# A change to a kernel

A Trainium2 kernel in Tile for eight cores. Each change is traced through the code before it is run; then its result is given, and at the end why.

## The inputs

From the reference program:

~~~python
D_MODEL = 1024
BATCH = 1
SEQ = 128
DEPTH = 1
DEC_BATCH = 1
DEC_SEQ = 512
PAST_LEN = 128
GRID_W = 64
EPS = 1e-6
POOL_WIDTH = 256
POOL_GROUPS = 4
POOL_WINDOWS = (2, 4, 8, 16)
HYENA_WIDTH = 256
HYENA_BANDS = 16
HYENA_EMB = 1 + 2 * HYENA_BANDS
HYENA_FFN = 64
SCONV_WIDTH = 256
NA_HEADS = 8
NA_HEAD_DIM = 64
NA_WIDTH = NA_HEADS * NA_HEAD_DIM
NA_ROWS = 8
NA_COLS = 16
QBLK_COLS = 16
KBLK_COLS = 32
CTX_QBLK = 128
N_BRANCH = 4
IN_WIDTH = POOL_WIDTH + 3 * HYENA_WIDTH + 3 * SCONV_WIDTH + 3 * NA_WIDTH
MOE_GROUPS = 4
MOE_EXPERTS_PER_GROUP = 8
MOE_TOP_K = 2
MOE_D_FF = 256
kernel_name = 'hybrid_dit_step'
~~~

The reference program's inputs, by name, type and shape, before any split over the cores:

~~~text
x_prompt: bfloat16 [1, 128, 1024]
x_sample: bfloat16 [1, 512, 1024]
cache_k: bfloat16 [1, 1, 128, 8, 64]
cache_v: bfloat16 [1, 1, 128, 8, 64]
c: bfloat16 [1, 1024]
c_ctx: bfloat16 [1024]
w_ada: bfloat16 [1, 1024, 6144]
b_ada: bfloat16 [1, 6144]
norm_mix: bfloat16 [1, 1024]
w_in: bfloat16 [1, 1024, 3328]
w_gate: bfloat16 [1, 1024, 4096]
b_gate: bfloat16 [1, 4096]
pool_w: bfloat16 [1, 4, 64, 64]
pool_scale: bfloat16 [1, 256]
hyena_conv: bfloat16 [1, 3, 768]
hyena_f1: bfloat16 [1, 33, 64]
hyena_fb1: bfloat16 [1, 64]
hyena_f2: bfloat16 [1, 64, 64]
hyena_fb2: bfloat16 [1, 64]
hyena_f3: bfloat16 [1, 64, 256]
hyena_freq: bfloat16 [1, 64]
hyena_decay: bfloat16 [1, 256]
hyena_bias: bfloat16 [1, 256]
sconv_w: bfloat16 [1, 3, 256]
na_rpb: bfloat16 [1, 8, 15, 31]
w_br_a: bfloat16 [1, 256, 1024]
w_br_b: bfloat16 [1, 256, 1024]
w_br_c: bfloat16 [1, 256, 1024]
w_br_d: bfloat16 [1, 512, 1024]
w_out: bfloat16 [1, 1024, 1024]
norm_ffn: bfloat16 [1, 1024]
w_route_group: bfloat16 [1, 1024, 4]
b_route_group: bfloat16 [1, 4]
w_route_exp: bfloat16 [1, 4, 1024, 8]
b_route_exp: bfloat16 [1, 4, 8]
w_e_gate: bfloat16 [1, 4, 8, 1024, 256]
w_e_up: bfloat16 [1, 4, 8, 1024, 256]
w_e_down: bfloat16 [1, 4, 8, 256, 1024]
norm_final: bfloat16 [1024]
~~~

## The kernel

This version passes the check below. Parts that the changes do not touch are left out, as marked.

~~~python
import numpy as np
import ml_dtypes
from concourse import mybir, bass
BF = mybir.dt.bfloat16
F32 = mybir.dt.float32
I32 = mybir.dt.int32
AF = mybir.ActivationFunctionType
ALU = mybir.AluOpType
AX = mybir.AxisListType
ALLC = ("core_a", "core_b", "hbm")
GRP = [list(range(8))]
EPS = 1e-6
NTOK = 640
SHIFTS = (0, -8, -8, -16)
def input_shard_spec():
    return {
        "cache_k": (None, None, None, ALLC, None),
        "cache_v": (None, None, None, ALLC, None),
        "na_rpb": (None, ALLC, None, None),
        "pool_w": (None, ("core_a", "core_b"), None, "hbm"),
        "pool_scale": (None, ALLC),
        "hyena_f3": (None, None, ALLC),
        "hyena_decay": (None, ALLC),
        "hyena_bias": (None, ALLC),
        "sconv_w": (None, None, ALLC),
        "w_br_a": (None, None, ALLC),
        "w_br_b": (None, None, ALLC),
        "w_br_c": (None, None, ALLC),
        "w_br_d": (None, None, ALLC),
        "w_e_gate": (None, ("core_a", "core_b"), "hbm", None, None),
        "w_e_up": (None, ("core_a", "core_b"), "hbm", None, None),
        "w_e_down": (None, ("core_a", "core_b"), "hbm", None, None),
    }
def _bf(a):
    return np.ascontiguousarray(a).astype(ml_dtypes.bfloat16)
def _dft(L):
    n = 3 * L // 2
    half = n // 2
    k = np.arange(half) + 0.5
    t = np.arange(L)
    ang = 2 * np.pi * np.outer(t, k) / n
    fwd = np.concatenate([np.cos(ang), np.sin(ang)], axis=1)
    ang2 = 2 * np.pi * np.outer(k, t + L // 2) / n
    inv = np.concatenate([np.cos(ang2), np.sin(ang2)], axis=0) * (2.0 / n)
    return fwd, inv
def _ztab(L):
    t = np.arange(L, dtype=np.float64)
    w = (2.0 * np.pi / L) * t
    bands = np.linspace(1e-4, 15, 16)
    return np.concatenate([(t / (L - 1))[:, None], np.cos(w[:, None] * bands), -np.sin(w[:, None] * bands)], axis=-1)
def _consts():
    c = {}
    ident = np.eye(128)
    tri = np.zeros((128, 80))
    for p in range(80):
        tri[:p, p] = 1.0
    ones = np.ones((128, 128))
    iota = np.tile(np.arange(128)[None, :], (128, 1))
    fold = np.zeros((128, 144))
    fold[np.arange(128), 64 + np.arange(128) % 16] = 1.0
    c["misc"] = _bf(np.concatenate([ident, tri, ones, iota, fold], axis=1))
    fs, gs = _dft(512)
    fp, gpp = _dft(128)
    c["fs"] = _bf(fs.reshape(4, 128, 768).transpose(1, 0, 2).reshape(128, -1))
    c["gs"] = _bf(gs.reshape(6, 128, 512).transpose(1, 0, 2).reshape(128, -1))
    gpt = np.zeros((128, 2, 128))
    gpt[:96] = gpp.reshape(2, 96, 128).transpose(1, 0, 2)
    c["fgp"] = _bf(np.concatenate([fp, gpt.reshape(128, 256)], axis=1))
    c["zt"] = np.ascontiguousarray(np.concatenate([_ztab(128), _ztab(512)], axis=0).T).astype(np.float32)
    dist = np.zeros((128, 5))
    dist[:, 0] = -np.abs(np.arange(128) - 64) / 64.0
    for j in range(4):
        dist[:, 1 + j] = -np.abs(np.arange(128) + 128 * j - 256) / 256.0
    f32c = np.zeros((128, 8))
    f32c[:, 0:5] = dist
    f32c[:, 5] = 640 + np.arange(128)
    f32c[:, 6] = -0.5
    f32c[:, 7] = -640 - np.arange(128)
    c["f32c"] = f32c.astype(np.float32)
    mask = np.zeros((16, 8, 4, 8, 32), np.float32)
    for n in range(4):
        kcs = 16 * n + SHIFTS[n]
        for i in range(16):
            qc = 16 * n + i
            ws = min(max(qc - 8, 0), 48)
            for j in range(32):
                kc = kcs + j
                if not (ws <= kc < ws + 16):
                    mask[i, :, n, :, j] = -1e30
    c["mask"] = _bf(mask.reshape(128, 1024))
    pa = np.zeros((4, 128, 11, 128))
    for g, win in enumerate((2, 4, 8, 16)):
        def amat(L):
            t = np.arange(L)
            lo = np.clip(t - win // 2, 0, L)
            hi = np.clip(t - win // 2 + win, 0, L)
            a = np.zeros((L, L))
            for x in range(L):
                a[lo[x]:hi[x], x] = 1.0 / (hi[x] - lo[x])
                a[x, x] -= 1.0
            return a
        pa[g, :, 0] = amat(128)
        a = amat(512)
        b = 1
        for j in range(4):
            for k in (j - 1, j, j + 1):
                if 0 <= k < 4:
                    pa[g, :, b] = a[k * 128:(k + 1) * 128, j * 128:(j + 1) * 128]
                    b += 1
    c["pool"] = _bf(pa.reshape(4, 128, 11 * 128))
    vals = np.zeros((80, 8, 4, 5))
    for r in range(8):
        vals[:, r, :, 0] = 80 * r
    vals[:, :, :, 1] = np.arange(80)[:, None, None]
    vals[:, :, :, 4] = 1.0
    c["vals"] = _bf(vals.reshape(80, 160))
    return c
def kernel(tc, ins, outs):
    nc = tc.nc
    sp, ac, gp, ve, pe = nc.sync, nc.scalar, nc.gpsimd, nc.vector, nc.tensor
    C = {k: nc.inline_tensor(v, name="cst_" + k).ap() for k, v in _consts().items()}
    def I(name):
        a = ins[name]
        return a.ap() if hasattr(a, "ap") and callable(a.ap) else a[:]
    pid = nc.sync.partition_id()
    with tc.sbuf_pool(name="sb", bufs=1) as sb, tc.sbuf_pool(name="wk", bufs=2) as wk, \
            tc.psum_pool(name="psa", bufs=4) as psa, tc.psum_pool(name="pst", bufs=2) as pst, \
            tc.psum_pool(name="pss", bufs=2) as pss:
        _body(tc, nc, ins, outs, C, pid, sb, wk, psa, pst, pss)
def _body(tc, nc, ins, outs, C, pid, sb, wk, psa, pst, pss):
    sp, ac, gp, ve, pe = nc.sync, nc.scalar, nc.gpsimd, nc.vector, nc.tensor
    ds = bass.ds
    TAGS = {"wo": "b1", "yx": "b1", "yfa": "b1", "junk2": "b12", "xg2": "b11", "xn2": "b7", "xgt2": "b12", "xgt3": "b13", "xt": "b2", "wgu2": "b2", "hT": "b3", "sel": "b3", "x2": "b11", "wcat": "b16", "wed2": "b16", "x1": "hn0", "kva": "zt", "wad2": "b4", "adb": "b4",
            "ht0": "ht", "ht1": "ht", "hct": "ht", "hr0": "hr", "hr1": "hr", "zt1": "hr", "yt": "hn0", "fs": "b5", "yda": "b5", "weu3": "b5",
            "gs": "b6", "wed3": "b6", "wgt": "b7", "weg3": "b7", "mask": "b8", "h2": "b8", "dhi": "b9", "zrow": "b9",
            "wad1": "b10", "G2": "b10", "y3a": "b11", "prod": "b12", "yf": "b12", "gt": "b13", "mo": "b13",
            "s3": "b14", "nlb": "b9", "hn0": "hn0", "poolc": "b15"}
    def T(shape, dt, name):
        return sb.tile(shape, dt, name=name, tag=TAGS.get(name, name))
    def W(shape, dt, tag, bufs=None):
        return wk.tile(shape, dt, name=tag, tag=tag) if bufs is None else wk.tile(shape, dt, name=tag, tag=tag, bufs=bufs)
    def PA():
        return psa.tile([128, 512], F32, name="pa", tag="pa")
    def PT():
        return pst.tile([128, 1024], BF, name="pt", tag="pt")
    def PS():
        return pss.tile([128, 512], F32, name="psm", tag="psm")
    def act(out, in_, func, **kw):
        return ac.activation(out, in_, func, **kw)
    gate_i = [0]
    def after(ap):
        g = nc.dram_tensor(f"gate{gate_i[0]}", [1, 1], ap.dtype)
        gate_i[0] += 1
        sp.dma_start(out=g.ap(), in_=ap)
    crow = T([26, 128], BF, "crow")
    frow = T([3, 64], BF, "frow")
    misc = T([128, 608], BF, "misc")
    ident = misc[:, 0:128]
    tri = misc[0:80, 128:208]
    ones = misc[:, 208:336]
    iota = misc[:, 336:464]
    fold = misc[:, 464:608]
    wad1 = T([128, 8, 256], BF, "wad1")
    wada = ins["w_ada"][0].rearrange("(k p) e -> p k e", p=128)
    xt = T([128, 5, 1024], BF, "xt")
    xs = ins["x_sample"][0].rearrange("(r c) d -> c r d", c=64)
    f32c = T([128, 8], F32, "f32c")
    win = ins["w_in"][0].rearrange("(k p) e -> p k e", p=128)
    wcat = T([128, 8, 448], BF, "wcat")
    w0, w1, w2, w3 = wcat[:, :, 0:128], wcat[:, :, 128:256], wcat[:, :, 256:352], wcat[:, :, 352:448]
    grp = pid // 2
    prow = T([16, 128], BF, "prow")
    zt = T([33, 640], F32, "zt")
    hf1 = T([33, 64], BF, "hf1")
    hf2 = T([64, 64], BF, "hf2")
    hf3 = T([64, 32], BF, "hf3")
    dec = T([128, 32], BF, "dec")
    wad2 = T([128, 8, 512], BF, "wad2")
    bad2 = T([8, 128], BF, "bad2")
    identf = T([128, 128], F32, "identf")
    rpad = T([16, 64], BF, "rpad")
    rpd = nc.dram_tensor("rpd", [18, 64], BF)
    bias = T([128, 4, 256], BF, "bias")
    mask = T([128, 4, 256], BF, "mask")
    rpe = nc.dram_tensor("rpe", [3, 16, 15, 32], BF)
    ckd = T([128, 128], BF, "ckd")
    cv = T([128, 64], BF, "cv")
    fs = T([128, 4, 768], BF, "fs")
    fgp = T([128, 448], BF, "fgp")
    poolc = T([128, 11, 128], BF, "poolc")
    poolw = T([128, 32], BF, "poolw")
    wgt = T([128, 8, 4, 128], BF, "wgt")
    wgs = ins["w_gate"][0].rearrange("(k p) (b c) -> p k b c", p=128, b=4)
    gs = T([128, 6, 512], BF, "gs")
    hp = T([96, 644], BF, "hp")
    zc = T([32, 644], BF, "zc")
    def bcast(out_ap, in_ap, **kw):
        with tc.collective(replica_groups=GRP, shared_outs=[out_ap], sems=1) as cc:
            (r,) = cc.sems
            inc = cc.remote_dma_broadcast_einops(out_ap, in_ap, remote_sem=r, **kw)
            cc.wait_inc(r, inc, acquire=[out_ap])
    def warm(n):
        pw = PA()
        for i in range(n):
            pe.matmul(pw[:], lhsT=ident, rhs=xt[:, 1, 0:512], start=True, stop=True)
    E = mybir.EngineType
    man = tc.manual_schedule(engines={E.SP, E.PE, E.Activation, E.DVE, E.Pool})
    man.__enter__()
    ve.memset(prow[:], 0.0)
    ac.dma_start(out=crow[0:8, :], in_=ins["c"][0].rearrange("(k p) -> k p", p=128))
    ac.dma_start(out=crow[8:16, :], in_=ins["c_ctx"].ap().rearrange("(k p) -> k p", p=128))
    ac.dma_start(out=crow[18:26, :], in_=ins["norm_mix"][0].rearrange("(k p) -> k p", p=128))
    gp.memset(rpad[:], 0.0)
    gp.dma_start(out=rpad[0:15, 16:47], in_=ins["na_rpb"][0, 0])
    gp.dma_start(out=frow[0:1, :], in_=ins["hyena_freq"].ap())
    gp.dma_start(out=frow[1:2, :], in_=ins["hyena_fb1"].ap())
    gp.dma_start(out=frow[2:3, :], in_=ins["hyena_fb2"].ap())
    gp.dma_start(out=hf1[:], in_=ins["hyena_f1"][0])
    gp.dma_start(out=f32c[:], in_=C["f32c"])
    gp.dma_start(out=rpd[1:17, :], in_=rpad[:])
    gp.dma_start(out=hf2[:], in_=ins["hyena_f2"][0])
    gp.dma_start(out=hf3[:], in_=ins["hyena_f3"][0])
    gp.dma_start(out=dec[:], in_=ins["hyena_decay"][0].partition_broadcast(128))
    sp.dma_start(out=misc[:], in_=C["misc"])
    for j in range(4):
        sp.dma_start(out=xt[:, 1 + j, :], in_=xs[16 * j:16 * j + 16])
    sp.dma_start(out=xt[:, 0, :], in_=ins["x_prompt"][0])
    sp.dma_start(out=crow[16:18, :], in_=ins["b_ada"][0][ds(pid * 256, 256)].rearrange("(j p) -> j p", p=128))
    sp.dma_start(out=wad1[:], in_=wada[:, :, ds(pid * 256, 256)])
    sp.dma_start(out=zt[:], in_=C["zt"])
    sp.dma_start(out=w0[:, :, 0:64], in_=win[:, :, ds(pid * 64 + 1792, 64)])
    sp.dma_start(out=w0[:, :, 64:128], in_=win[:, :, ds(pid * 64 + 2304, 64)])
    MAGIC = 12582912.0
    sil = T([16, 128], BF, "sil")
    act(sil[:], crow[0:16, :], AF.Silu)
    ss = T([128, 6], F32, "ss")
    ve.memset(ss[:, 5:6], 0.0)
    junk = T([128, 1024], BF, "junk")
    junk2 = T([128, 1024], BF, "junk2")
    for j in (1, 3, 0):
        act(junk[:], xt[:, j, :], AF.Square, accum_out=ss[:, j:j + 1])
    pt = PT()
    pe.transpose(pt[:, 0:16], sil[:], ident[0:16, 0:16])
    pe.transpose(pt[:, 16:42], crow[:], ident[0:26, 0:26])
    scT = T([128, 16], BF, "scT")
    prA = T([128, 16], F32, "prA")
    ve.scalar_tensor_tensor(out=junk2[:], in0=xt[:, 2, :], scalar=1.0, in1=xt[:, 2, :], op0=ALU.mult, op1=ALU.mult, accum_out=ss[:, 2:3])
    ve.tensor_copy(out=scT[:], in_=pt[:, 0:16])
    ve.tensor_copy(out=prA[:, 0:10], in_=pt[:, 32:42])
    scv = scT[:].rearrange("p (m k) -> p k m", m=2)
    ve.scalar_tensor_tensor(out=junk2[:], in0=xt[:, 4, :], scalar=1.0, in1=xt[:, 4, :], op0=ALU.mult, op1=ALU.mult, accum_out=ss[:, 4:5])
    pt = PT()
    pe.transpose(pt[0:64, 0:3], frow[:], ident[0:3, 0:3])
    prF = T([64, 3], F32, "prF")
    ve.tensor_copy(out=prF[:], in_=pt[0:64, 0:3])
    hf1f = T([33, 64], F32, "hf1f")
    ve.tensor_copy(out=hf1f[:], in_=hf1[:])
    hf2f = T([64, 64], F32, "hf2f")
    ve.tensor_copy(out=hf2f[:], in_=hf2[:])
    fsc = T([64, 1], F32, "fsc")
    ve.tensor_scalar(out=fsc[:], in0=prF[:, 0:1], scalar1=1.0 / (2 * np.pi), scalar2=None, op0=ALU.mult)
    fbs = T([64, 2], F32, "fbs")
    ve.tensor_mul(out=fbs[:], in0=prF[:, 1:3], in1=fsc[:].to_broadcast([64, 2]))
    msx = T([128, 5], F32, "msx")
    ve.tensor_scalar(out=msx[:], in0=ss[:, 0:5], scalar1=1.0 / 1024, scalar2=EPS, op0=ALU.mult, op1=ALU.add)
    rstd = T([128, 5], F32, "rstd")
    gp.tensor_tensor(out=rstd[:], in0=msx[:], in1=f32c[:, 6:7].to_broadcast([128, 5]), op=ALU.pow)
    rhi = T([128, 5], BF, "rhi")
    ve.tensor_copy(out=rhi[:], in_=rstd[:])
    rhf = T([128, 5], F32, "rhf")
    ve.tensor_copy(out=rhf[:], in_=rhi[:])
    rlo = T([128, 5], F32, "rlo")
    ve.tensor_sub(out=rlo[:], in0=rstd[:], in1=rhf[:])
    dhi = T([128, 5, 128], BF, "dhi")
    dlo = T([128, 5, 128], BF, "dlo")
    warm(10)
    pa = PS()
    for j in range(2):
        for k in range(8):
            pe.matmul(pa[:, 2 * j:2 * j + 2], lhsT=wad1[:, k, j * 128:(j + 1) * 128], rhs=scv[:, k, :], start=(k == 0), stop=(k == 7))
    adm = T([128, 2, 2], F32, "adm")
    for j in range(2):
        ve.tensor_scalar(out=adm[:, j, :], in0=pa[:, 2 * j:2 * j + 2], scalar1=prA[:, j:j + 1], scalar2=None, op0=ALU.add)
    for j in (1, 2, 3, 4, 0):
        ve.tensor_scalar(out=dhi[:, j, :], in0=ident, scalar1=rhf[:, j:j + 1], scalar2=None, op0=ALU.mult)
        ve.tensor_scalar(out=dlo[:, j, :], in0=ident, scalar1=rlo[:, j:j + 1], scalar2=None, op0=ALU.mult)
    adall = T([128, 8, 4], F32, "adall")
    bcast(adall[:], adm[:].rearrange("p j m -> p (j m)"), repeat="R p f -> S p R f")
    adv = adall[:].rearrange("p r (j m) -> p (r j) m", m=2)
    geff = T([128, 8, 2], F32, "geff")
    ve.scalar_tensor_tensor(out=geff[:], in0=adv[:, 8:16, :], scalar=1.0,
                            in1=prA[:, 2:10].unsqueeze(2).to_broadcast([128, 8, 2]), op0=ALU.add, op1=ALU.mult)
    def filt_mm(w, h):
        pS = PA()
        pP = PS()
        pe.matmul(pS[0:64, :], lhsT=w[:], rhs=h[:, 128:640], start=True, stop=True)
        pe.matmul(pP[0:64, 0:128], lhsT=w[:], rhs=h[:, 0:128], start=True, stop=True)
        return pS, pP
    pS1, pP1 = filt_mm(hf1f, zt)
    tt = T([64, 640], F32, "ht0")
    rr = T([64, 640], F32, "hr0")
    hn0 = T([64, 640], F32, "hn0")
    act(tt[:, 128:640], pS1[0:64, :], AF.Identity, scale=fsc[:], bias=fbs[:, 0:1])
    act(tt[:, 0:128], pP1[0:64, 0:128], AF.Identity, scale=fsc[:], bias=fbs[:, 0:1])
    after(adm[0:1, 0, 0:1])
    sp.dma_start(out=w1[:, :, 0:64], in_=win[:, :, ds(pid * 64 + 2816, 64)])
    sp.dma_start(out=w1[:, :, 64:128], in_=win[:, :, ds(grp * 64, 64)])
    for b in range(3):
        sp.dma_start(out=w2[:, :, b * 32:(b + 1) * 32], in_=win[:, :, ds(pid * 32 + 256 + 256 * b, 32)])
    sp.dma_start(out=mask[:].rearrange("p a b -> p (a b)"), in_=C["mask"])
    sp.dma_start(out=prow[0:4, :], in_=ins["b_gate"][0].rearrange("(b c) -> b c", b=4)[:, ds(pid * 128, 128)])
    sp.dma_start(out=prow[4:7, 0:96].rearrange("t (b c) -> t b c", b=3),
                 in_=ins["hyena_conv"][0].rearrange("t (b c) -> t b c", b=3)[:, :, ds(pid * 32, 32)])
    sp.dma_start(out=prow[7:10, 0:32], in_=ins["sconv_w"][0])
    sp.dma_start(out=prow[10:11, 0:32], in_=ins["pool_scale"].ap())
    sp.dma_start(out=prow[11:12, 0:32], in_=ins["hyena_bias"].ap())
    sp.dma_start(out=ckd[:, 0:64], in_=ins["cache_k"][0, 0, :, 0, :])
    sp.dma_start(out=ckd[:, 64:128], in_=ins["cache_k"][0, 0, :, 0, :])
    sp.dma_start(out=cv[:], in_=ins["cache_v"][0, 0, :, 0, :])
    for b in range(3):
        sp.dma_start(out=w3[:, :, b * 32:(b + 1) * 32], in_=win[:, :, ds(pid * 32 + 1024 + 256 * b, 32)])
    for i, sh in enumerate((0, -8, -16)):
        gp.dma_start(out=rpe[i].rearrange("i d j -> d i j"), in_=bass.AP(rpd, 64 + 31 + sh, [[64, 15], [-1, 16], [1, 32]]))
    for n in range(4):
        i = -SHIFTS[n] // 8
        sp.dma_start(out=bias[:, n, :], in_=bass.AP(rpe, i * 7680 + 7 * 32, [[480, 16], [-32, 8], [1, 256]]))
    sp.dma_start(out=fs[:].rearrange("p a b -> p (a b)"), in_=C["fs"])
    sp.dma_start(out=fgp[:], in_=C["fgp"])
    sp.dma_start(out=wgt[:, :, 0, :], in_=wgs[:, :, 0, ds(pid * 128, 128)])
    sp.dma_start(out=gs[:].rearrange("p a b -> p (a b)"), in_=C["gs"])
    sp.dma_start(out=wgt[:, :, 1, :], in_=wgs[:, :, 1, ds(pid * 128, 128)])
    sp.dma_start(out=poolw[0:64, :], in_=ins["pool_w"][0, 0])
    sp.dma_start(out=poolc[:].rearrange("p a b -> p (a b)"), in_=C["pool"][ds(grp, 1)].rearrange("o p f -> (o p) f"))
    for b in range(2, 4):
        sp.dma_start(out=wgt[:, :, b, :], in_=wgs[:, :, b, ds(pid * 128, 128)])
    wbr = []
    for nm, q in (("w_br_a", 2), ("w_br_b", 2), ("w_br_c", 2), ("w_br_d", 4)):
        t = T([128, q, 128], BF, nm + "_t")
        sp.dma_start(out=t[:], in_=ins[nm][0].rearrange("(p q) c -> p q c", q=q))
        wbr.append(t)
    for m_ in range(2):
        sp.dma_start(out=bad2[4 * m_:4 * m_ + 4, :], in_=ins["b_ada"][0][ds(pid * 512 + 2048, 512)].rearrange("(j p) -> j p", p=128))
    gp.tensor_copy(out=identf[:], in_=ident)
    sp.dma_start(out=wad2[:], in_=wada[:, :, ds(pid * 512 + 2048, 512)])
    xo = T([80, 1024], BF, "xo")
    sp.dma_start(out=xo[0:16, :], in_=ins["x_prompt"][0][ds(pid * 16, 16)])
    sp.dma_start(out=xo[16:80, :], in_=ins["x_sample"][0][ds(pid * 64, 64)])
    gp.tensor_scalar(out=rr[:], in0=tt[:], scalar1=MAGIC, scalar2=MAGIC, op0=ALU.add, op1=ALU.subtract)
    gp.tensor_sub(out=tt[:], in0=tt[:], in1=rr[:])
# ... lines 350 to 352 left out
    for k in range(8):
        pa = PA()
# ... lines 355 to 358 left out
        if k % 2 == 0:
            ve.tensor_scalar(out=hT[:, k, 128:640], in0=pa[:], scalar1=geff[:, k, 0:1], scalar2=adv[:, k, 0:1], op0=ALU.mult, op1=ALU.add)
        else:
            act(hT[:, k, 128:640], pa[:], AF.Identity, scale=geff[:, k, 0:1], bias=adv[:, k, 0:1])
    act(hn0[:], tt[:], AF.Sin, scale=6.2831852)
    for kk in range(2):
        pa = PA()
# ... lines 366 to 370 left out
        for k4 in range(4):
            k = kk * 4 + k4
            if kk == 0:
                ve.tensor_scalar(out=hT[:, k, 0:128], in0=pa[:, k4 * 128:(k4 + 1) * 128], scalar1=geff[:, k, 1:2], scalar2=adv[:, k, 1:2], op0=ALU.mult, op1=ALU.add)
            else:
                act(hT[:, k, 0:128], pa[:, k4 * 128:(k4 + 1) * 128], AF.Identity, scale=geff[:, k, 1:2], bias=adv[:, k, 1:2])
    edec = T([128, 5, 32], F32, "edec")
    zrow = T([128, 1024], BF, "zrow")
    yD = nc.dram_tensor("yD", [768, 1024], BF)
    gp.memset(zrow[:], 0.0)
    for j in range(3):
        sp.dma_start(out=yD[j * 128:(j + 1) * 128, :], in_=zrow[:])
    wr = T([128, 4, 8, 8], BF, "wr")
    wrg = T([128, 8, 4], BF, "wrg")
    sp.dma_start(out=wrg[:], in_=ins["w_route_group"][0].rearrange("(p k) g -> p k g", k=8))
    for g in range(4):
        sp.dma_start(out=wr[:, g], in_=ins["w_route_exp"][0, g].rearrange("(p k) e -> p k e", k=8))
    br = T([1, 36], BF, "br")
    sp.dma_start(out=br[:, 0:4], in_=ins["b_route_group"].ap())
    sp.dma_start(out=br[:, 4:36], in_=ins["b_route_exp"][0].flatten().unsqueeze(0))
    vals = T([80, 8, 4, 5], BF, "vals")
    sp.dma_start(out=vals[:].rearrange("p a b c -> p (a b c)"), in_=C["vals"])
    nfb = T([80, 1024], BF, "nfb")
    sp.dma_start(out=nfb[:], in_=ins["norm_ffn"][0].partition_broadcast(80))
# ... lines 395 to 397 left out
        sp.dma_start(out=wo[:, 2 * i:2 * i + 2], in_=wos[:, 2 * i:2 * i + 2])
    weg, weu, wed = [], [], []
    def load_expert(e, part=3):
        if e == 2:
            ab = T([128, 2, 8, 256], BF, "wgu2")
            a, bb = ab[:, 0], ab[:, 1]
        else:
            a = T([128, 8, 256], BF, f"weg{e}")[:]
            bb = T([128, 8, 256], BF, f"weu{e}")[:]
        d = T([128, 2, 1024], BF, f"wed{e}")
        sp.dma_start(out=a, in_=ins["w_e_gate"][0, 0, e].rearrange("(k p) f -> p k f", p=128))
# ... lines 409 to 411 left out
        def rest():
            sp.dma_start(out=bb, in_=ins["w_e_up"][0, 0, e].rearrange("(k p) f -> p k f", p=128))
            sp.dma_start(out=d[:], in_=ins["w_e_down"][0, 0, e].rearrange("(k p) f -> p k f", p=128))
        if part == 3:
            rest()
        return rest
    def proj(wt, m, part="SP", bufs=None):
        pS, pP = bufs or (PA(), PS())
        for k in range(8 if "S" in part else 0):
            pe.matmul(pS[0:m, :], lhsT=wt[:, k, 0:m], rhs=hT[:, k, 128:640], start=(k == 0), stop=(k == 7))
        for k in range(8 if "P" in part else 0):
            pe.matmul(pP[0:m, 0:128], lhsT=wt[:, k, 0:m], rhs=hT[:, k, 0:128], start=(k == 0), stop=(k == 7))
        return pS, pP
    q2 = T([128, 640], BF, "q2")
    k2 = T([128, 640], BF, "k2")
    def qk_out(sl, p):
        ve.tensor_scalar(out=q2[0:64, sl], in0=p[0:64], scalar1=0.125, scalar2=None, op0=ALU.mult)
        ve.scalar_tensor_tensor(out=q2[64:128, sl], in0=p[0:64], scalar=0.125, in1=q2[0:64, sl], op0=ALU.mult, op1=ALU.subtract)
        act(k2[64:128, sl], p[64:128], AF.Copy)
        act(k2[0:64, sl], p[64:128], AF.Copy)
# ... lines 432 to 462 left out
    def S(n):
        pa = PA()
        if n < 0:
            pe.matmul(pa[:, 0:128], lhsT=q2[:, 0:128], rhs=k2[:, 0:128], start=True, stop=True)
        else:
            kcs = 16 * n + SHIFTS[n]
            ql = q2[:, 128 + 128 * n:256 + 128 * n]
            pe.matmul(pa[:, 0:128], lhsT=ql, rhs=ck2[:], start=True, stop=True)
            pe.matmul(pa[:, 128:384], lhsT=ql, rhs=k2[:, 128 + kcs * 8:384 + kcs * 8], start=True, stop=False)
            pe.matmul(pa[:, 128:384], lhsT=ident, rhs=bias[:, n, :].rearrange("p (r j) -> p j r", r=8), start=False, stop=True)
        w = 128 if n < 0 else 384
        nmx = W([128, 1], F32, "nmx", bufs=5)
        ve.tensor_reduce(out=nmx[:], in_=pa[:, 0:w], axis=AX.X, op=ALU.max, negate=True)
        P = W([128, 384], BF, "P", bufs=3)
# ... lines 477 to 479 left out
    def SM(n):
        w, P, sm = st[n]
        rc = W([128, 1], F32, "rc", bufs=5)
        ve.reciprocal(out=rc[:], in_=sm[:])
        ve.tensor_scalar(out=P[:, 0:w], in0=P[:, 0:w], scalar1=rc[:], scalar2=None, op0=ALU.mult)
    def TR(n):
        w, P, sm = st[n]
        ptt = PT()
        for c in range(w // 128):
            pe.transpose(ptt[:, c * 128:(c + 1) * 128], P[:, c * 128:(c + 1) * 128], ident)
        PTt = W([128, 384], BF, "PTt", bufs=3)
        act(PTt[:, 0:w], ptt[:, 0:w], AF.Copy)
        st[n] = PTt
    def PV(n):
        PTt = st[n]
        po = PS()
        if n < 0:
            pe.matmul(po[0:64, 0:128], lhsT=Vt[:, 8, :], rhs=PTt[:, 0:128], start=True, stop=True)
            act(yd[:, 0:128], po[0:64, 0:128], AF.Copy)
            return
        pe.matmul(po[0:64, 0:128], lhsT=cv[:], rhs=PTt[:, 0:128], start=True, stop=False)
        for h in range(2):
            pe.matmul(po[0:64, 0:128], lhsT=Vt[:, 2 * n + h, :], rhs=PTt[:, 128 + h * 128:256 + h * 128], start=False, stop=(h == 1))
        act(yd[:, 128 + 128 * n:256 + 128 * n], po[0:64, 0:128], AF.Copy)
    def tperm(ap):
        return ap.rearrange("p (c r) -> p r c", r=8)
    def tnat(ap):
        return ap.rearrange("p (r c) -> p r c", r=8)
    pS, pP = proj(w2, 96)
    ve.tensor_add(out=bias[:], in0=bias[:], in1=mask[:])
    S(-1)
    S(0)
# ... lines 512 to 545 left out
    def gate_mm(b):
        return (b,) + proj(wgt[:, :, b, :], 128)
    def gate_act(g):
        b, pS, pP = g
        act(gt[:, b, 128:640], pS[:], AF.Tanh, scale=0.5, bias=bg2[:, b:b + 1])
        act(gt[:, b, 0:128], pP[:, 0:128], AF.Tanh, scale=0.5, bias=bg2[:, b:b + 1])
# ... lines 552 to 569 left out
    for j in range(5):
        off = 0 if j == 0 else 130 + (j - 1) * 128
        pe.transpose(pt[:, j * 32:(j + 1) * 32], u[:, off:off + 128], ident[0:32, 0:32])
    ve.tensor_copy(out=un[:], in_=pt[:, 0:160].rearrange("p (a b) -> p a b", a=5))
# ... lines 574 to 594 left out
    pa = PS()
# ... lines 596 to 609 left out
    pa = PA()
# ... lines 611 to 613 left out
    for j in range(4):
        kk = [k for k in (j - 1, j, j + 1) if 0 <= k < 4]
        for i, k in enumerate(kk):
            pe.matmul(pa[0:64, j * 128:(j + 1) * 128], lhsT=pn[:, 1 + k, :], rhs=poolc[:, b, :], start=(i == 0), stop=(i == len(kk) - 1))
            b += 1
# ... lines 619 to 621 left out
    pa = PS()
# ... lines 623 to 645 left out
    pa = PS()
# ... lines 647 to 667 left out
    for (o, uo, p) in ((128, 130, pi1[0:32, :]), (0, 0, pi2[0:32, 0:128])):
        n = 512 if o else 128
        ve.scalar_tensor_tensor(out=yt[:, o:o + n], in0=u[:, uo:uo + n], scalar=prT[0:32, 11:12], in1=p, op0=ALU.mult, op1=ALU.add)
        if o:
            ve.tensor_mul(out=tperm(y3[:, 1, 128:640]), in0=tnat(yt[:, 128:640]), in1=tnat(hc[0:32, 130:642]))
        else:
            ve.tensor_mul(out=y3[:, 1, 0:128], in0=yt[:, 0:128], in1=hc[0:32, 0:128])
    g = gate_mm(2)
# ... lines 676 to 682 left out
    adD = nc.dram_tensor("adD", [2, 8, 512], BF)
    y3a = T([128, 2, 3, 640], BF, "y3a")
    yda = T([128, 4, 640], BF, "yda")
    kva = T([128, 8, 128], BF, "kva")
    with tc.collective(replica_groups=GRP, shared_outs=[y3a[:], yda[:], adD.ap()], sems=3) as cc:
        r1, r2, r3 = cc.sems
        i2 = cc.remote_dma_broadcast_einops(yda[:], yd[:], remote_sem=r2, repeat="R (p q) f -> S (R p) q f", sizes=dict(q=4))
        i1 = cc.remote_dma_broadcast_einops(y3a[:], y3[:], remote_sem=r1, repeat="R (p q) b f -> S (R p) q b f", sizes=dict(q=2))
        i3 = cc.remote_dma_broadcast_einops(adD.ap().rearrange("m r (j f) -> m r j f", j=4), adr[:], remote_sem=r3, repeat="R (m j) f -> S m R j f", sizes=dict(m=2))
        cc.wait_inc(r2, i2, acquire=[yda[:]])
        cc.wait_inc(r1, i1, acquire=[y3a[:]])
        cc.wait_inc(r3, i3, acquire=[adD.ap()])
    adb = T([80, 4, 1024], BF, "adb")
    sp.dma_start(out=adb[0:16].rearrange("p a b -> p (a b)"), in_=adD[1].flatten().partition_broadcast(16))
    sp.dma_start(out=adb[16:80].rearrange("p a b -> p (a b)"), in_=adD[0].flatten().partition_broadcast(64))
    for j in range(3, 6):
        sp.dma_start(out=yD[j * 128:(j + 1) * 128, :], in_=zrow[:])
    mT = T([128, 8, 80], BF, "mT")
    prod = T([128, 4, 640], BF, "prod")
    def br_mm(b, o, n):
        pa = PA()
        nq = 4 if b == 3 else 2
        for q in range(nq):
            rhs = yda[:, q, o:o + n] if b == 3 else y3a[:, q, b, o:o + n]
            pe.matmul(pa[:, 0:n], lhsT=wbr[b][:, q, :], rhs=rhs, start=(q == 0), stop=(q == nq - 1))
        ve.scalar_tensor_tensor(out=prod[:, b, o:o + n], in0=gt[:, b, o:o + n], scalar=1.0, in1=pa[:, 0:n], op0=ALU.add, op1=ALU.mult)
# ... lines 709 to 718 left out
    pa = PA()
# ... lines 720 to 729 left out
    mall = T([128, 8, 80], BF, "mall")
    bcast(mall[:], mT[:], rearrange="R p S t -> S p R t")
    warm2 = PA()
    for i in range(14):
# ... lines 734 to 738 left out
    QS = (slice(0, 512), slice(512, 768), slice(768, 1024))
    for i, sl in enumerate(QS):
        pa = PA()
        w = sl.stop - sl.start
# ... lines 743 to 747 left out
    def rms(name, s2):
        a = T([80, 1], F32, name + "a")
        ve.tensor_reduce(out=a[:], in_=s2, axis=AX.X, op=ALU.add)
        cq = T([80, 1], F32, name + "c")
        gp.tensor_tensor(out=cq[:], in0=a[:], in1=f32c[0:80, 6:7], op=ALU.pow)
        return cq
    rs2 = rms("r2", ss2[:])
    h2 = T([80, 1024], BF, "h2")
# ... lines 756 to 765 left out
    hD = nc.dram_tensor("hD", [640, 1024], BF)
    cmb = T([80, 32], F32, "cmb")
    cma = T([80, 8, 4], F32, "cma")
    with tc.collective(replica_groups=GRP, shared_outs=[hD.ap(), cma[:], kva[:]], sems=3) as cc:
        r1, r2, r4 = cc.sems
        i1 = cc.remote_dma_broadcast_einops(hD.ap(), h2[:], remote_sem=r1, repeat="R p f -> S (R p) f")
        pl = PS()
        for k in range(8):
# ... lines 774 to 776 left out
        lg = T([80, 36], F32, "lg")
        ve.tensor_copy(out=lg[:], in_=pl[0:80, 0:36])
        ngm = T([80, 1], F32, "ngm")
        ve.tensor_reduce(out=ngm[:], in_=lg[:, 0:4], axis=AX.X, op=ALU.max, negate=True)
        ge = T([80, 4], F32, "ge")
        gsum = T([80, 1], F32, "gsum")
        act(ge[:], lg[:, 0:4], AF.Exp, bias=ngm[:], accum_out=gsum[:])
        gm = T([80, 4], F32, "gm")
        ve.tensor_scalar(out=gm[:], in0=lg[:, 0:4], scalar1=ngm[:], scalar2=0.0, op0=ALU.add, op1=ALU.is_lt)
        elm = T([80, 32], F32, "elm")
        ve.scalar_tensor_tensor(out=elm[:].rearrange("p (g e) -> p g e", g=4), in0=gm[:].unsqueeze(2).to_broadcast([80, 4, 8]), scalar=-1e30,
                                in1=lg[:, 4:36].rearrange("p (g e) -> p g e", g=4), op0=ALU.mult, op1=ALU.add)
        m8 = T([80, 8], F32, "m8")
        ve.max(out=m8[:], in_=elm[:])
        nm1 = T([80, 1], F32, "nm1")
        ve.tensor_scalar(out=nm1[:], in0=m8[:, 0:1], scalar1=-1.0, scalar2=None, op0=ALU.mult)
        ee = T([80, 32], F32, "ee")
        e2 = T([80, 1], F32, "e2")
        act(e2[:], m8[:, 1:2], AF.Exp, bias=nm1[:])
        act(ee[:], elm[:], AF.Exp, bias=nm1[:])
        den = T([80, 1], F32, "den")
        ve.scalar_tensor_tensor(out=den[:], in0=e2[:], scalar=1.0, in1=gsum[:], op0=ALU.add, op1=ALU.mult)
        rden = T([80, 1], F32, "rden")
        ve.reciprocal(out=rden[:], in_=den[:])
        ve.scalar_tensor_tensor(out=cmb[:], in0=elm[:], scalar=m8[:, 1:2], in1=ee[:], op0=ALU.is_ge, op1=ALU.mult)
        ve.tensor_scalar(out=cmb[:], in0=cmb[:], scalar1=rden[:], scalar2=None, op0=ALU.mult)
        i2 = cc.remote_dma_broadcast_einops(cma[:], cmb[:].rearrange("p (s e) -> p s e", s=8), remote_sem=r2, rearrange="R p S e -> S p R e")
        i4 = cc.remote_dma_broadcast_einops(kva[:], kv[:], remote_sem=r4, repeat="R p f -> S p R f")
        cc.wait_inc(r1, i1, acquire=[hD.ap()])
        cc.wait_inc(r2, i2, acquire=[cma[:]])
        cc.wait_inc(r4, i4, acquire=[kva[:]])
    ac.preload_act_table(AF.Silu)
    after(cma[0:1, 0, 0:1])
    ld2()
    mk = T([80, 36], BF, "mk")
    ve.memset(mk[:, 32:36], 0.0)
    cmf = cma[:].rearrange("p r e -> p (r e)")
    ve.tensor_scalar(out=mk[:, 0:32], in0=cmf, scalar1=0.0, scalar2=None, op0=ALU.is_gt)
    pq = PS()
    pe.matmul(pq[0:80, 0:36], lhsT=tri, rhs=mk[:], start=True, stop=False)
    for r in range(8):
        pe.matmul(pq[0:80, 4 * (r + 1):36].rearrange("p (r e) -> p r e", e=4), lhsT=ones[0:80, 0:80],
                  rhs=mk[:, 4 * r:4 * r + 4].unsqueeze(1).to_broadcast([80, 8 - r, 4]), start=False, stop=(r == 7))
    mk0 = T([80, 32], F32, "mk0")
    ve.tensor_scalar(out=mk0[:], in0=cmf, scalar1=0.0, scalar2=1000.0, op0=ALU.is_le, op1=ALU.mult)
    ve.tensor_copy(out=vals[:, :, :, 2], in_=cma[:])
    ve.tensor_sub(out=vals[:, :, :, 3], in0=cma[:], in1=vals[:, :, :, 2])
    cntf = T([1, 4], F32, "cntf")
    ve.tensor_copy(out=cntf[:], in_=pq[0:1, 32:36])
    pos = T([80, 32], F32, "pos")
    ve.tensor_add(out=pos[:], in0=pq[0:80, 0:32], in1=mk0[:])
    def warm_pe(n):
        pw = PA()
        for i in range(n):
            pe.matmul(pw[:], lhsT=ident, rhs=wbr[3][:].rearrange("p a b -> p (a b)"), start=True, stop=True)
    sela = T([80, 4, 8, 128], BF, "sel")
    def select(e):
        for r in range(8):
            ve.tensor_scalar(out=sela[:, e, r, :], in0=iota[0:80, :], scalar1=pos[:, 4 * r + e:4 * r + e + 1], scalar2=None, op0=ALU.is_equal)
    def index_mm(e):
        pi = PS()
        for r in range(8):
            pe.matmul(pi[:, 0:5], lhsT=sela[:, e, r, :], rhs=vals[:, r, e, :], start=(r == 0), stop=(r == 7))
        return pi
    def fetch(e, pi, it=None, xg=None):
        iva = (it or it1)[0]
        ve.tensor_copy(out=iva[:, e, :], in_=pi[:, 0:5])
        ig = W([128, 1], I32, "ig", bufs=4)
        ve.tensor_add(out=ig[:], in0=iva[:, e, 0:1], in1=iva[:, e, 1:2])
        if xg is None:
            xg = (W([128, 1024], BF, "xg", bufs=2) if e < 2 else T([128, 1024], BF, f"xgt{e}"))[:]
        gp.indirect_dma_start(out=xg, out_offset=None, in_=hD.ap(), in_offset=bass.IndirectOffsetOnAxis(ap=ig[:, :1], axis=0))
        return xg
    def islots(n):
        return (T([128, 4, 5], F32, "iva" + n), T([128, 4], F32, "idf" + n), T([128, 4], I32, "isc" + n), T([128, 4], F32, "wsl" + n))
    it1 = islots("1")
    it2 = islots("2")
    yx = T([128, 5, 1024], BF, "yx")
    def slots(it=None):
        iva, idf, isc, wsl = it or it1
        ve.scalar_tensor_tensor(out=idf[:], in0=iva[:, :, 0], scalar=f32c[:, 5:6], in1=iva[:, :, 1], op0=ALU.add, op1=ALU.add)
        ve.scalar_tensor_tensor(out=isc[:], in0=iva[:, :, 4], scalar=f32c[:, 7:8], in1=idf[:], op0=ALU.mult, op1=ALU.add)
        ve.tensor_add(out=wsl[:], in0=iva[:, :, 2], in1=iva[:, :, 3])
    def gather_T(xg, xgT=None):
        if xgT is None:
            xgT = W([128, 8, 128], BF, "xgT")[:]
        pts = []
        for h in range(2):
            pt = PT()
            for k in range(4):
                pe.transpose(pt[:, k * 128:(k + 1) * 128], xg[:, (4 * h + k) * 128:(4 * h + k + 1) * 128], ident)
            pts.append(pt)
        ve.tensor_copy(out=xgT[:, 0:4], in_=pts[0][:, 0:512].rearrange("p (k c) -> p k c", k=4))
        act(xgT[:, 4:8], pts[1][:, 0:512].rearrange("p (k c) -> p k c", k=4), AF.Copy)
        return xgT
    def gate_up(e, xgT, mid=None, hid=None):
        pg = PA()
        for f in range(4):
            if f == 2 and mid is not None:
                mid()
            wt = weg[e] if f < 2 else weu[e]
            for k in range(8):
                pe.matmul(pg[:, f * 128:(f + 1) * 128], lhsT=wt[:, k, (f % 2) * 128:(f % 2) * 128 + 128], rhs=xgT[:, k, :], start=(k == 0), stop=(k == 7))
        sg = W([128, 256], BF, "sg")
        act(sg[:], pg[:, 0:256], AF.Silu)
        if hid is None:
            hid = W([128, 2, 128], BF, "hid")[:]
        ve.tensor_mul(out=hid.rearrange("p a b -> p (a b)"), in0=sg[:], in1=pg[:, 256:512])
        return hid
    def down(e, hid, it=None):
        iva, idf, isc, wsl = it or it1
        ye = W([128, 1024], BF, "ye")
        for hf in range(2):
            pd = PA()
            for f in range(2):
                pe.matmul(pd[:], lhsT=hid[:, f, :], rhs=wed[e][:, f, hf * 512:hf * 512 + 512], start=(f == 0), stop=(f == 1))
            if hf == 0:
                ve.tensor_scalar(out=ye[:, 0:512], in0=pd[:], scalar1=wsl[:, e:e + 1], scalar2=None, op0=ALU.mult)
            else:
                act(ye[:, 512:1024], pd[:], AF.Copy, scale=wsl[:, e:e + 1])
        gp.indirect_dma_start(out=yD.ap(), out_offset=bass.IndirectOffsetOnAxis(ap=isc[:, e:e + 1], axis=0), in_=ye[:], in_offset=None, compute_op=ALU.add)
    cmx = T([1, 1], I32, "cmx")
    ve.tensor_reduce(out=cmx[:], in_=cntf[0:1, :], axis=AX.X, op=ALU.max)
    d = [None] * 4
    xT = [None] * 4
    hd = [None] * 4
    select(0)
    warm_pe(2)
    p0 = index_mm(0)
    select(1)
    d[0] = fetch(0, p0)
    after(d[0][0:1, 0:1])
    load_expert(3)
    nlb = T([80, 1024], BF, "nlb")
    sp.dma_start(out=nlb[:], in_=ins["norm_final"].ap().partition_broadcast(80))
    sp.dma_start(out=outs[2][0, 0], in_=kva[:, :, 0:64])
    sp.dma_start(out=outs[3][0, 0], in_=kva[:, :, 64:128])
    warm_pe(2)
    p1 = index_mm(1)
    select(2)
    d[1] = fetch(1, p1)
    warm_pe(3)
    p2 = index_mm(2)
    select(3)
    d[2] = fetch(2, p2)
    warm_pe(3)
    p3 = index_mm(3)
    d[3] = fetch(3, p3)
    slots()
    warm_pe(3)
    xT[0] = gather_T(d[0])
    def nxt(e):
        if e > 0:
            down(e - 1, hd[e - 1])
        if e < 3:
            xT[e + 1] = gather_T(d[e + 1])
    with tc.collective(replica_groups=GRP, shared_outs=[yx[:]], sems=3) as cc:
        for e in range(4):
            hd[e] = gate_up(e, xT[e], lambda: nxt(e))
        down(3, hd[3])
        ve.tensor_scalar(out=nlb[:], in0=nlb[:], scalar1=32.0, scalar2=None, op0=ALU.mult)
        warm_pe(8)
        engs = (E.PE, E.Activation, E.DVE, E.Pool, E.SP)
        cnt = nc.values_load(cmx[0:1, 0:1], engines=engs, min_val=0, max_val=640)
        with tc.If(cnt > 128):
            with tc.For_i(0, 4):
                ve.tensor_scalar(out=pos[:], in0=pos[:], scalar1=-128.0, scalar2=None, op0=ALU.add)
                for e in range(4):
                    select(e)
                    xe = fetch(e, index_mm(e), it2)
                    slots(it2)
                    down(e, gate_up(e, gather_T(xe)), it2)
        warm_pe(18)
        rs = cc.sems
        for i, sl in enumerate(QS):
            inc = cc.remote_dma_broadcast_einops(yx[:, :, sl], yD[0:640, sl], remote_sem=rs[i], rearrange="R (S c j) f -> S (R j) c f", sizes=dict(c=5, j=16))
        for i, sl in enumerate(QS):
            cc.wait_inc(rs[i], inc, acquire=[yx[:, :, sl]])
    ss3 = T([80, 4], F32, "ss3")
    ve.memset(ss3[:, 3:4], 1024.0 * EPS)
    x2 = T([80, 1024], F32, "x2")
    yf = T([80, 1024], BF, "yf")
    xn2 = T([80, 1024], F32, "xn2")
    for i, sl in enumerate(QS):
        pa = PA()
        w = sl.stop - sl.start
        for c in range(5):
            pe.matmul(pa[0:80, 0:w], lhsT=fold[:, 64 - 16 * c:144 - 16 * c], rhs=yx[:, c, sl], start=(c == 0), stop=(c == 4))
        ve.tensor_mul(out=x2[:, sl], in0=pa[0:80, 0:w], in1=adb[:, 3, sl])
        ve.tensor_add(out=x2[:, sl], in0=x2[:, sl], in1=x1[:, sl])
        act(junk[0:80, sl], x2[:, sl], AF.Square, accum_out=ss3[:, i:i + 1])
        if i == 0:
            gp.tensor_mul(out=xn2[:, sl], in0=x2[:, sl], in1=nlb[:, sl])
        if i == 1:
            ve.tensor_mul(out=xn2[:, sl], in0=x2[:, sl], in1=nlb[:, sl])
    rs3 = rms("r3", ss3[:])
    ve.tensor_mul(out=xn2[:, QS[2]], in0=x2[:, QS[2]], in1=nlb[:, QS[2]])
    act(yf[:, 0:384], xn2[:, 0:384], AF.Copy, scale=rs3[:])
    ve.tensor_scalar(out=yf[:, 384:1024], in0=xn2[:, 384:1024], scalar1=rs3[:], scalar2=None, op0=ALU.mult)
    yfa = T([80, 8, 1024], BF, "yfa")
    bcast(yfa[:], yf[:], repeat="R p f -> S p R f")
    sp.dma_start(out=outs[0][0].rearrange("(r p) d -> p r d", r=8), in_=yfa[0:16])
    sp.dma_start(out=outs[1][0].rearrange("(r p) d -> p r d", r=8), in_=yfa[16:80])
    man.__exit__(None, None, None)
~~~

## The check

Each version is built for the chip and then run in the instruction-level simulator with its race detector on. The run must end, and the outputs must be finite and agree with the reference within bounds. A version can fail by a data race, a semaphore race, a deadlock, NaN or inf, wrong values, a read of memory that it has not written, or a refusal by the build. The simulator fills memory that was never written with NaN and refuses most reads of bytes that still belong to an earlier tile. Tile gives a tile its slot at its first write; tiles of one tag take their slots in the order in which the code first writes them, while other ready work may be reordered; a deadlock over slots is found when the kernel is built.

## Change 1, to the kernel above

~~~diff
--- before.py
+++ after.py
@@ -1,6 +1,7 @@
 import numpy as np
 import ml_dtypes
 from concourse import mybir, bass
+from concourse.libnrt import PhysicalAddress, get_dma_mask_from_physical, logical_to_physical_core_id
 BF = mybir.dt.bfloat16
 F32 = mybir.dt.float32
 I32 = mybir.dt.int32
@@ -127,6 +128,16 @@
             tc.psum_pool(name="psa", bufs=4) as psa, tc.psum_pool(name="pst", bufs=2) as pst, \
             tc.psum_pool(name="pss", bufs=2) as pss:
         _body(tc, nc, ins, outs, C, pid, sb, wk, psa, pst, pss)
+def _chip_plan(node):
+    phys = [logical_to_physical_core_id(k, node) for k in range(128)]
+    out = {}
+    for k, ph in enumerate(phys):
+        first = k - k % 8
+        root = phys[first]
+        masks = [get_dma_mask_from_physical(p, root) for p in phys[first + 1:first + 8]]
+        mask = get_dma_mask_from_physical(ph, root) if k % 8 else 0
+        out[ph] = (k % 8, root, mask, sum(m.bit_count() for m in masks))
+    return out
 def _body(tc, nc, ins, outs, C, pid, sb, wk, psa, pst, pss):
     sp, ac, gp, ve, pe = nc.sync, nc.scalar, nc.gpsimd, nc.vector, nc.tensor
     ds = bass.ds
@@ -974,7 +985,22 @@
     act(yf[:, 0:384], xn2[:, 0:384], AF.Copy, scale=rs3[:])
     ve.tensor_scalar(out=yf[:, 384:1024], in0=xn2[:, 384:1024], scalar1=rs3[:], scalar2=None, op0=ALU.mult)
     yfa = T([80, 8, 1024], BF, "yfa")
-    bcast(yfa[:], yf[:], repeat="R p f -> S p R f")
-    sp.dma_start(out=outs[0][0].rearrange("(r p) d -> p r d", r=8), in_=yfa[0:16])
-    sp.dma_start(out=outs[1][0].rearrange("(r p) d -> p r d", r=8), in_=yfa[16:80])
+    plans = [_chip_plan(0), _chip_plan(1)]
+    with tc.collective(replica_groups=GRP, shared_outs=[yfa[:]], sems=1) as cc:
+        (r,) = cc.sems
+        cc.wait_entry_barrier(synchronizes=[yfa[:]])
+        for arm in tc.SwitchCoreId([E.Pool], n=128 if plans[0] == plans[1] else 512):
+            rank, root, mask, total = plans[arm.node_id_4 & 1][arm.pa.phys]
+            if rank == 0:
+                cc.wait_inc(r, total, acquire=[yfa[:]])
+            else:
+                pa_ = PhysicalAddress.from_phys(root)
+                cc.remote_dma(yfa[:, rank, :], yf[:], remote_sem=r, pid=pa_.pnc, routing_id=pa_.rid, dma_engine_mask=mask)
+    oc = outs[0][0].rearrange("(r p) d -> p r d", r=8)
+    ol = outs[1][0].rearrange("(r p) d -> p r d", r=8)
+    with tc.If(pid == 0):
+        sp.dma_start(out=oc[:, 0], in_=yf[0:16])
+        sp.dma_start(out=ol[:, 0], in_=yf[16:80])
+        sp.dma_start(out=oc[:, 1:8], in_=yfa[0:16, 1:8])
+        sp.dma_start(out=ol[:, 1:8], in_=yfa[16:80, 1:8])
     man.__exit__(None, None, None)
~~~

### Trace

1. The diff, in order.
- The import adds `PhysicalAddress`, `get_dma_mask_from_physical` and `logical_to_physical_core_id`.
- `_chip_plan(node)` builds a host-side dict from each of 128 physical ids to (rank, root, mask, total). It touches no chip memory.
- The final `bcast(yfa[:], yf[:], ...)` becomes a collective with one semaphore `r`, an entry barrier on `yfa`, and a Pool switch over core ids. Rank 0 waits; ranks 1 to 7 each send `yf` to `yfa[:, rank, :]` on the root.
- The two unconditional output stores become four SP stores under `tc.If(pid == 0)`. Slice 0 comes from `yf`, slices 1 to 7 from `yfa`.
- Shapes and tags stay: `yfa` is [80, 8, 1024] bf16 on tag `b1`, and `yf` is [80, 1024] bf16 on `b12`. No PSUM bank is touched.

2. Plan values. For k = 0, `first` = 0 and `root = phys[0]`; the seven masks belong to phys[1] to phys[7], and the entry is (0, root, 0, total). For k = 1 it is (1, phys[0], mask of phys[1], total). For k = 11, `first` = 8, so the rank is 3 and the root is phys[8]. For k = 127, `first` = 120, the rank is 7 and the root is phys[120]. Every group of eight thus has one root and seven distinct senders. `GRP = [list(range(8))]` also has eight ranks, and the lowest logical core of a group is the one with `pid` 0. Rank and `pid` agree.

3. Does every switch arm find a key? The dict is keyed by `ph` for all 128 logical cores of a node, and the lookup is `plans[arm.node_id_4 & 1][arm.pa.phys]`. With equal plans 128 arms suffice; otherwise 512 arms cover four nodes, folded by `& 1` onto the two plans. The only variable that could collide, `pa`, is avoided by the name `pa_`. The lookup closes, given that the arm's physical id uses the numbering that the helper returns.

4. Does the count match? Rank 0 executes `cc.wait_inc(r, total, ...)`, with `total = sum(m.bit_count() for m in masks)`. Each sender passes `dma_engine_mask=mask`, the same function of the same pair (sender, root). The seven masks in the sum are exactly the seven masks used. The Trainium skill's DMA page says that a semaphore counts participating engines, each engine's last descriptor being a strongly ordered +1; it also says SWDGE ordinarily posts from all 16 engines and that the sequencer or Pool can add an excess. It does not give the increment of a masked remote DMA. One increment per selected engine is the reading under which bit counts are the right unit; the printed lines do not contradict it.

5. Could a partial count pass the wait early? The skill warns that DMAs sharing a semaphore can fill an intermediate count. Here the threshold is the sum over all seven sends, with no later send on `r`. If six sends have finished and the seventh lacks one engine, the value is `total - 1` and Pool keeps waiting. The full value implies all seven pieces have landed. Senders neither wait on `r` nor receive increments, so no increment is left over for another wait.

6. Can a remote write hit bytes still in use on the root? `yfa` shares `b1` with `wo` and `yx`. The last readers of `yx` are the `fold` matmuls, `rhs=yx[:, c, sl]`, on each core. A fast sender could otherwise overwrite a slow root's `yx`. The line `cc.wait_entry_barrier(synchronizes=[yfa[:]])` stands before the switch, outside any arm, so all eight cores take part and the root's slot is released before any sender starts. Senders and root run one program, so the slot address is the same on all. That question closes at the barrier.

7. Do the seven writes overlap? Sender 1 writes bytes 2048 to 4095 of the free row on partitions 0 to 79; sender 4 writes 8192 to 10239; sender 7 writes 14336 to 16383. Each is 1024 × 2 bytes, disjoint. Slice 0 stays unwritten on the root.

8. Is that hole read? `oc[:, 0]` and `ol[:, 0]` take `yf[0:16]` and `yf[16:80]`; the other stores read `yfa[..., 1:8]`. Slice 0 is never read. On the destination side, `rearrange("(r p) d -> p r d", r=8)` gives 16 × 8 × 1024 and 64 × 8 × 1024; indexing `[:, 0]` gives [16, 1024] and [64, 1024], matching the sources.

9. Is `yf` complete before it is sent? ScalarE writes columns 0 to 383 and VectorE 384 to 1023. Both the Pool send and the SP store name `yf` as source, so tracked dependencies order them. Nothing writes `yf` afterwards.

10. Is SP ordered behind Pool's wait? The wait is inside an arm on Pool only, and carries `acquire=[yfa[:]]`. The SP stores read `yfa`, which makes that acquire their producer. So its wait precedes the stores of `yfa` on SP. On cores 1 to 7 no store runs and no wait on `r` is needed, so no cycle appears.

11. Is the condition legal? `pid = nc.sync.partition_id()` is held by SP, and all four instructions inside are SP DMAs. The earlier `tc.If(cnt > 128)` loaded its value for five engines because its body uses them; this body does not. bf16 to output with plain copies needs no cast.

12. What of the outputs on cores 1 to 7? `outs[0]` and `outs[1]` are now unwritten there, whereas all cores wrote them before. `outs[2]` and `outs[3]` are still written everywhere. Should the comparison take each core's copy, NaN fill would show at once. Core 0 alone assembles all 128 and 512 rows, a complete result; the check as stated does not say whose copy it reads. This stays the main open risk rather than a shown fault.

13. Weighing. No race, slot or shape fault was found. The riskiest new access is the remote write into the root's reused `b1` bytes, closed by `wait_entry_barrier`; the read is closed by the wait for `total` with its acquire. The residual doubts are the seven unwritten copies (NaN if compared) and the masked DMA's increment. The forecast is a pass, with moderate confidence.

Verdict before the run: it passes the check (chance of passing: 62 in 100).

### Result

The version passed the check.

## Why change 1 passed

A near version read memory that it had not written, or went out of bounds:

~~~text
concourse.bass_interp.WorkerFailure: Worker process crashed during simulation: 3 (exit code 1), 4 (exit code 1), 5 (exit code 1), 6 (exit code 1), 7 (exit code 1), 8 (exit code 1)
Worker 3 raised RuntimeError: Attempt to read data for sbuf tensor yfa_2075 (id: 244) accessed memory that's potentially conflicting with
- wo_449 (line 150, id: 72)
- yx_1234 (line 150, id: 184)
~~~

From that version to this one:

~~~diff
--- before.py
+++ after.py
@@ -999,7 +999,8 @@
     oc = outs[0][0].rearrange("(r p) d -> p r d", r=8)
     ol = outs[1][0].rearrange("(r p) d -> p r d", r=8)
-    sp.dma_start(out=oc[:, 0], in_=yf[0:16])
-    sp.dma_start(out=ol[:, 0], in_=yf[16:80])
-    sp.dma_start(out=oc[:, 1:8], in_=yfa[0:16, 1:8])
-    sp.dma_start(out=ol[:, 1:8], in_=yfa[16:80, 1:8])
+    with tc.If(pid == 0):
+        sp.dma_start(out=oc[:, 0], in_=yf[0:16])
+        sp.dma_start(out=ol[:, 0], in_=yf[16:80])
+        sp.dma_start(out=oc[:, 1:8], in_=yfa[0:16, 1:8])
+        sp.dma_start(out=ol[:, 1:8], in_=yfa[16:80, 1:8])
     man.__exit__(None, None, None)
~~~

The easiest place to break is the read of `yfa` on cores that nobody sends to. Every send goes to `root`, so on cores 1 to 7 no byte of `yfa` is written. There its slot on tag `b1` still belongs to the earlier tenants `wo` and `yx`.

In the near version all eight cores ran `in_=yfa[0:16, 1:8]` and `in_=yfa[16:80, 1:8]`. Its message names that read: `yfa_2075` conflicting with `wo_449` and `yx_1234`. Only the guard differs. With `with tc.If(pid == 0):` only the root stores, and slice 0, which no rank sends, comes from `yf`.

A wait could not have helped the other cores. Here `cc.wait_inc` executes nothing itself; it makes later accesses of `yfa` on that core wait for the count, and the join of the arms pads the other arms up to the largest count. So a dependent there would proceed over bytes that never arrived. The deciding rule, that bytes of an earlier tile may not be read, comes from the check and its message.

On the root, `acquire=[yfa[:]]` holds the stores until `total`. The line `cc.wait_entry_barrier(synchronizes=[yfa[:]])` stands between the last reads of `yx` and the sends; removing it is not run.

On a chip. No chip run of this version is shown, and a pass in the simulator leaves that open.

The trace in hindsight. The forecast was right. Steps 8 and 10 decided it: slice 0 comes from `yf`, and on cores 1 to 7 "no store runs". The old-tile bytes of `yfa` there were not named.

Step 3 is false in "The only variable that could collide, `pa`": `mask` is also rebound, over the tile; no later printed line reads that tile.

Step 4 is false in "Rank 0 executes `cc.wait_inc(r, total, ...)`", step 5 in "Pool keeps waiting", and step 10 in "The wait is inside an arm on Pool only": `wait_inc` executes nothing here, and the SP stores carry the wait. Step 5's "Senders neither wait on `r` nor receive increments" overlooks that the join pads their count.

Step 4's increment per mask bit was a guess; the run ended and passed. Step 12's doubt is settled: unwritten outputs on cores 1 to 7 are accepted.

To carry over. When a broadcast to all cores becomes a gather to one root, check that every later read of the destination is confined to the root and to slices that some rank sends, since an announced wait does not make the bytes exist on other cores.
